# A change to a kernel

A Trainium2 kernel in raw Bass. Each change is traced through the code before it is run; then its result is given, and at the end why.

## The inputs

From the reference program:

~~~python
D_MODEL = 1024
BATCH = 1
SEQ = 1024
DEPTH = 1
CHUNK = 128
A_WIDTH = D_MODEL
A_GROUPS = 8
A_GROUP_DIM = A_WIDTH // A_GROUPS
N_HEADS = 16
HEAD_DIM = 64
B_WIDTH = N_HEADS * HEAD_DIM
DILATED_PATTERNS = ((128, 1), (512, 4), (2048, 16))
BLOCK = 128
N_BRANCHES = 2
EPS = 1e-6
NEG_INF = -1e30
IN_COLS = 3 * A_WIDTH + 4 * B_WIDTH + N_BRANCHES * D_MODEL
DEPTH_2 = 2
N_A = DEPTH_2 // 2
N_B = DEPTH_2 - N_A
EXPAND = 2
D_INNER = EXPAND * D_MODEL
SSM_HEAD_DIM = 64
SSM_HEADS = D_INNER // SSM_HEAD_DIM
N_GROUPS = 4
HEADS_PER_GROUP = SSM_HEADS // N_GROUPS
D_STATE = 128
CONV_K = 4
CONV_DIM = D_INNER + 2 * N_GROUPS * D_STATE
IN_PROJ_DIM = 2 * D_INNER + 2 * N_GROUPS * D_STATE + SSM_HEADS
DT_MIN = 0.001
DT_MAX = 0.1
SB_HEAD_DIM = 64
SB_HEADS = D_MODEL // SB_HEAD_DIM
SB_WIDTH = SB_HEADS * SB_HEAD_DIM
SB_BLOCK = 128
PLE_DIM = 256
NORM_EPS = 1e-6
_drawn_inputs = setup_inputs
def setup_inputs(seed=0):
    out = dict(first_inputs(seed))
    for name, value in second_inputs(seed + 1).items():
        if name != "x":
            out[name + "_2"] = value
    return out
def setup_inputs(seed=0):
    import zlib
    import numpy as np
    out = dict(_drawn_inputs(seed))
    spreads = {}
    factors = {'g_v': 6.271,
     'm_conv_b_2': 5.911,
     'kv_norm_2': 4.08,
     'k_norm_2': 8.0,
     's_norm_2': 4.242,
     'q_norm_2': 8.0,
     'ple_norm_2': 5.928}
    for name, (base, spread) in spreads.items():
        noise = np.random.default_rng([zlib.crc32(name.encode()), seed]).standard_normal(out[name].shape)
        drawn = base * np.exp(spread * noise) if base else spread * noise
        out[name] = __import__('jax').numpy.asarray(drawn.astype(out[name].dtype))
    for name, factor in factors.items():
        out[name] = (out[name] * factor).astype(out[name].dtype)
    return out
~~~

## The kernel

This version passes the check below. Parts that the changes do not touch are left out, as marked.

~~~python
from contextlib import ExitStack
import numpy as np
import concourse.bass as bass
from concourse import mybir
F32 = mybir.dt.float32
F32R = mybir.dt.float32r
ALU = mybir.AluOpType
ACT = mybir.ActivationFunctionType
P = 128
S = 1024
DM = 1024
KT = DM // P
NC = S // P
# ... lines 14 to 18 left out
NEG = -1e30
GROUPS = 4
# ... lines 21 to 32 left out
VEC, N_VEC = {}, 0
# ... lines 34 to 38 left out
class Kernel:
    def __init__(self, nc, ctx, io):
        self.nc, self.io = nc, io
        self.taken = []
        def sb(name, shape, dt=F32):
            return ctx.enter_context(nc.sbuf_tensor(name, shape, dt))
# ... lines 45 to 60 left out
        def sem(name):
            self.taken.append(self.nc.alloc_semaphore(prefix + name))
            return self.taken[-1]
# ... lines 64 to 82 left out
    def split_lo(self, dve, lap, s):
        dve.wait_ge(self.w_hi, 2 * lap + (s + 1))
        dve.tensor_tensor(self.wlo[:, s, :, :], self.wraw[:, s, :, :],
                          self.whi[:, s, :, :].bitcast(F32), ALU.subtract).then_inc(self.w_lo, 1)
# ... lines 87 to 104 left out
    def tile_lo(self, dve, xlo, xhi, src, k, gain, hi_done, done):
        dve.wait_ge(hi_done, k + 1)
        high = xhi[:, k, :].bitcast(F32)
        if gain is None:
            dve.tensor_tensor(xlo[:, k, :], src[:, k, :], high, ALU.subtract).then_inc(done, 1)
        else:
            dve.scalar_tensor_tensor(xlo[:, k, :], src[:, k, :], self.gain(gain, k), high,
                                     ALU.mult, ALU.subtract).then_inc(done, 1)
# ... lines 113 to 143 left out
    def norm_root(self, act, sums, features, sums_done, root_done):
        act.wait_ge(sums_done, 1)
        act.activation(self.root[:, :], sums[:, 0:NC], ACT.Sqrt, scale=1.0 / features,
                       bias=self.eps[:, 0:1]).then_inc(root_done, 1)
# ... lines 148 to 164 left out
        sem = K.semaphores("v_")
# ... lines 166 to 287 left out
def stage_ug(K, D, xhi, xlo, vN, yhi, ylo):
    nc, io, n0 = K.nc, K.io, FIRST["ug"]
    with ExitStack() as ctx:
        sem = K.semaphores("ug_")
# ... lines 292 to 299 left out
        ws_land, bs_land, select_go = sem("ws_land"), sem("bs_land"), sem("select_go")
        wm_done, v_scaled, mix, biased, uy, y_done = sem("wm"), sem("vs"), sem("mix"), sem("biased"), sem("uy"), sem("y")
        y_hi, y_lo = sem("y_hi"), sem("y_lo")
        with nc.Block() as block:
# ... lines 304 to 307 left out
            def _(pool):
                pool.sem_inc(wm_done, 1)
                with pool.Fori(0, KT) as g:
# ... lines 311 to 316 left out
                    pool.sem_inc(select_go, 1)
                    pool.affine_select(out=wm[:, :], in_=ws[:, :], compare_op=ALU.is_ge, fill=0.0, base=0,
# ... lines 319 to 354 left out
            def _(dve):
# ... lines 356 to 360 left out
                def group(g, last=False):
                    gv = K.vec[:, bass.ds(g + VEC["g_v"], 1)]
# ... lines 363 to 381 left out
                    dve.tensor_tensor(ylo[:, g, :], y, yhi[:, g, :].bitcast(F32), ALU.subtract).then_inc(y_lo, 1)
# ... lines 383 to 391 left out
        sem = K.semaphores("pa_")
# ... lines 393 to 462 left out
def stage_attention(K, D, xhi, xlo, stack, out, y_first):
# ... lines 464 to 467 left out
    with ExitStack() as ctx:
        sem = K.semaphores(name + "_")
        sb = lambda n, shape: ctx.enter_context(nc.sbuf_tensor(f"{name}_{n}", shape, F32))
# ... lines 471 to 485 left out
        bias = sb("bias", [P, 2, S])
# ... lines 487 to 492 left out
        qk, biased, ex = sem("qk"), sem("biased"), sem("ex")
# ... lines 494 to 500 left out
        with nc.Block() as block:
            @block.sync
            def _(sp):
                for h in range(2):
                    sp.dma_start(bias[:, h, :], io["alibi"][h, :, :]).then_inc(b_land[h], 16)
                def pair(p):
                    for c in range(4):
# ... lines 508 to 510 left out
                        if c % 2 == 1:
                            h = c // 2
                            sp.wait_ge(biased, 16 * p + (8 * h + 8 + 1))
                            sp.dma_start(bias[:, h, :], io["alibi"][2 * p + (2 + h), :, :]).then_inc(b_land[h], 16)
# ... lines 515 to 524 left out
            def _(pool):
# ... lines 526 to 531 left out
                def low_k(p, q):
# ... lines 533 to 535 left out
                    for h in range(2):
                        rows_h = slice(HD * h, HD * h + HD)
                        pool.tensor_tensor(k_low[rows_h, h, :], kT[rows_h, :],
                                           stack[rows_h, q, 2 + h, :].bitcast(F32), ALU.subtract).then_inc(k_lo, 1)
# ... lines 540 to 662 left out
            def _(act):
# ... lines 664 to 684 left out
                def weights(p, r):
# ... lines 686 to 689 left out
                    act.activation(row, row, ACT.Exp, scale=-1.0,
                                   bias=stat[:, r:r + 1], accum_out=rsum[:, r:r + 1]).then_inc(ex, 1)
# ... lines 692 to 740 left out
            def _(dve):
# ... lines 742 to 754 left out
                def low_q(p, q, h):
                    dve.wait_ge(q_hi, p + 1)
                    rows_h = slice(HD * h, HD * h + HD)
                    dve.tensor_tensor(stack[HD - HD * h:P - HD * h, q, h, :], qT[rows_h, :],
                                      stack[rows_h, q, h, :].bitcast(F32), ALU.subtract).then_inc(q_lo, 1)
                def add_bias(p, r):
# ... lines 761 to 768 left out
                    dve.tensor_tensor_reduce(rows[:, ROW_AT[r]:ROW_AT[r] + n], scores[:, 0:n], bias[:, h, S - n:S],
                                             -1.0, 3e38, ALU.add, ALU.min, stat[:, r:r + 1]).then_inc(biased, 1)
                def normalise(p, r):
                    h, i = ROWS[r]
                    dve.wait_ge(ex, 16 * p + (r + 1))
# ... lines 774 to 777 left out
                def low_v(p, q, g):
                    dve.wait_ge(v_hi, 2 * p + (g + 1))
                    v = pV[:, :].rearrange("p (c d) -> p c d", d=P)
                    dve.tensor_tensor(v0[:, 4 * g:4 * g + 4, HD:P], v[:, :, 0:HD],
                                      v0[:, 4 * g:4 * g + 4, 0:HD].bitcast(F32), ALU.subtract)
                    dve.tensor_tensor(v1[:, q, 4 * g:4 * g + 4, 0:HD], v[:, :, HD:P],
                                      v1[:, q, 4 * g:4 * g + 4, HD:P].bitcast(F32), ALU.subtract).then_inc(v_lo, 1)
                def low_weights(p, u, g):
# ... lines 786 to 788 left out
                    dve.tensor_tensor(w_low[:, n % 2, 0:cols], turned[n % 2][:, 0:cols],
                                      w_high[:, n % 2, 0:cols].bitcast(F32), ALU.subtract).then_inc(t_lo, 1)
# ... lines 791 to 839 left out
        sem = K.semaphores("pb_")
# ... lines 841 to 907 left out
        sem = K.semaphores(name + "_")
# ... lines 909 to 964 left out
SH = 32
GH = SH // GROUPS
SD = 64
GC = GH * SD
# ... lines 969 to 973 left out
def stage_dt(K, x_sb, f_sb, xhi, xlo, dt, dte, acum, e_acum, e_end, acum_dram):
    nc, io = K.nc, K.io
    with ExitStack() as ctx:
        sem = K.semaphores("dt_")
        sb = lambda n, shape, dt=F32: ctx.enter_context(nc.sbuf_tensor("dt_" + n, shape, dt))
# ... lines 979 to 985 left out
        head = sb("head", [P, 2, SH])
        expA = sb("expA", [P, SH])
        rows = sb("rows", [SH, S])
        W = NC * SH
# ... lines 990 to 998 left out
        all_blocks = lambda t: t.unsqueeze(1).to_broadcast([P, NC, SH])
        with nc.Block() as block:
# ... lines 1001 to 1010 left out
            def _(pe):
# ... lines 1012 to 1025 left out
                for c in range(NC):
                    last = pe.transpose(pN[:, c * SH:c * SH + SH], rows[:, c * P:c * P + P], K.ident[0:SH, 0:SH])
# ... lines 1028 to 1031 left out
                for c in range(NC):
                    last = pe.matmul(D[0:SH, c * P:c * P + P], dA[:, c * SH:c * SH + SH], tri[:, :],
# ... lines 1034 to 1038 left out
            def _(act):
                act.wait_ge(landed, 48)
                K.norm_root(act, sums, DM, sums_done, root_done)
                act.activation(hi[:, :, :], raw[:, :, :], ACT.Copy).then_inc(h_done, 1)
                act.activation(expA[:, :], head[:, 1, :], ACT.Exp).then_inc(a_step, 1)
                for k in range(KT):
                    act.wait_ge(f_done, k + 1)
                    K.tile_hi(act, xhi, f_sb, k, "m_norm", x_hi)
                    K.square(act, f_sb[:, k, :], k, sq_done, acc_done)
                K.norm_root(act, sums, DM, sums2, root2)
                act.wait_ge(mm, 1)
                act.activation(rows[:, :], D[0:SH, :], ACT.Copy).then_inc(copied, 1)
                act.wait_ge(v_step, 2)
                act.activation(e[:, :], v[:, :], ACT.Abs).then_inc(a_step, 1)
                act.wait_ge(a_step, 2)
                act.activation(e[:, :], e[:, :], ACT.Exp, scale=-1.0).then_inc(a_step, 1)
                act.wait_ge(a_step, 3)
                act.activation(l[:, :], e[:, :], ACT.Ln, bias=K.ones[:, 0:1]).then_inc(a_step, 1)
                act.wait_ge(t_step, 2)
                act.activation(rows[:, :], D[0:SH, :], ACT.Copy).then_inc(copied, 1)
                act.wait_ge(v_step, 11)
                act.activation(e_acum[:, :], acum[:, :], ACT.Exp).then_inc(a_step, 1)
                act.activation(dte[:, :], dte[:, :], ACT.Exp).then_inc(a_step, 1)
                act.wait_ge(v_step, 12)
                act.activation(e_end[:, :], end[:, :], ACT.Exp).then_inc(a_step, 1)
            @block.vector
            def _(dve):
                dve.wait_ge(h_done, 1)
                dve.tensor_tensor(lo[:, :, :], raw[:, :, :], hi[:, :, :].bitcast(F32), ALU.subtract).then_inc(l_done, 1)
                K.norm_recip(dve, root_done, rtok_done)
                K.norm_copy(dve, spread, spread_done, r_done)
                for k in range(KT + 1):
                    if k < KT:
                        dve.scalar_tensor_tensor(f_sb[:, k, :], x_sb[:, k, :], K.gain("g_final", k), K.R[:, :],
                                                 ALU.mult, ALU.mult).then_inc(f_done, 1)
                    if k >= 1:
                        dve.wait_ge(f_done, k)
                        K.tile_lo(dve, xlo, xhi, f_sb, k - 1, "m_norm", x_hi, x_lo)
                dve.wait_ge(f_done, KT)
                K.norm_recip(dve, root2, rtok2)
                steps = [0]
                def step(ins):
                    steps[0] += 1
                    ins.then_inc(v_step, 1)
                    dve.wait_ge(v_step, steps[0])
                dve.wait_ge(t_step, 1)
                step(dve.tensor_tensor(by_head(v[:, :]), by_head(pN[:, 0:W]),
                                       K.rtok[:, :].unsqueeze(2).to_broadcast([P, NC, SH]), ALU.mult))
                dve.wait_ge(landed, 48)
                step(dve.tensor_tensor(by_head(v[:, :]), by_head(v[:, :]), all_blocks(head[:, 0, :]), ALU.add))
                K.norm_copy(dve, spread, spread2, r2)
                dve.wait_ge(a_step, 4)
                step(dve.tensor_scalar(d[:, :], e[:, :], 1.0, None, ALU.add))
                step(dve.tensor_scalar(d[:, :], d[:, :], -1.0, 1e-30, ALU.add, ALU.add))
                step(dve.reciprocal(r[:, :], d[:, :]))
                step(dve.scalar_tensor_tensor(l[:, :], l[:, :], 1e-30, r[:, :], ALU.add, ALU.mult))
                step(dve.tensor_tensor(l[:, :], l[:, :], e[:, :], ALU.mult))
                step(dve.scalar_tensor_tensor(dt[:, :], v[:, :], 0.0, l[:, :], ALU.max, ALU.add))
                step(dve.scalar_tensor_tensor(by_head(dA[:, :]), by_head(dt[:, :]), -1.0, all_blocks(expA[:, :]),
                                              ALU.mult, ALU.mult))
                dve.wait_ge(t_step, 3)
                step(dve.tensor_copy(acum[:, :], pA[:, 0:W]))
                step(dve.tensor_tensor(dte[:, :], pA[:, W:2 * W], acum[:, :], ALU.subtract))
# ... lines 1102 to 1107 stand in the diff
def stage_ssm(K, xhi, xlo, f_sb, dt, dte, acum, e_acum, e_end, acum_dram):
    nc, io, n0 = K.nc, K.io, FIRST["ssm"]
    with ExitStack() as ctx:
        sem = K.semaphores("ssm_")
        sb = lambda n, shape, dt=F32: ctx.enter_context(nc.sbuf_tensor("ssm_" + n, shape, dt))
        D = ctx.enter_context(nc.psum_tensor("ssm_D", [P, S], F32))
        pX = ctx.enter_context(nc.psum_tensor("ssm_pX", [P, H], F32))
        pCB = ctx.enter_context(nc.psum_tensor("ssm_pCB", [P, H], F32))
        pY = ctx.enter_context(nc.psum_tensor("ssm_pY", [P, S], F32))
        pS = ctx.enter_context(nc.psum_tensor("ssm_pS", [P, H], F32))
        pT = ctx.enter_context(nc.psum_tensor("ssm_pT", [P, H], F32))
        spaces = [D[:, 0:H], D[:, H:S], pX[:, :], pT[:, :], pS[:, :]]
        BANK_OF = (0, 1, 2, 3, 4, 2, 3, 0, 1, 2, 3, 0, 1, 2, 3, 4)
        banks = [spaces[b] for b in BANK_OF]
        LAST_USE = [max([e for e in range(o) if BANK_OF[e] == BANK_OF[o]], default=None) for o in range(2 * KT)]
        BC = sb("BC", [P, 2, S])
        xs = sb("xs", [P, GT, S])
        with ExitStack() as shared:
            scratch = shared.enter_context(nc.sbuf_tensor("ssm_scratch", [P, GT, S], F32))
        yhi = sb("yhi", [P, GT, S], F32R)
        xd_odd = scratch[:, GT - 1, :]
        with ExitStack() as shared:
            z = shared.enter_context(nc.sbuf_tensor("ssm_z", [P, GT, S], F32))
        ylo = sb("ylo", [P, GT, S], F32R)
        cb = sb("cb", [P, 2, 2, P])
        state, decayed = sb("state", [P, GC]), sb("decayed", [P, GC])
        y_sb = sb("y_sb", [P, GC])
        u = K.sq
        E = [K.sq[:, s, :].rearrange("p (h l) -> p h l", h=GH) for s in range(2)]
        x_dt, x_dte = [t[:, 0:GC] for t in (K.acc[:, :], xd_odd)], [t[:, GC:2 * GC] for t in (K.acc[:, :], xd_odd)]
        tmp = K.sq[:, 1, :]
# ... lines 1139 to 1145 stand in the diff
        silu, yz, y_hi, y_lo = sem("silu"), sem("yz"), sem("y_hi"), sem("y_lo")
        sq_done, acc_done = sem("sq"), sem("acc")
        sums_done, root_done, rtok_done = sem("sums"), sem("root"), sem("rtok")
        spread_done, r_done, scaled = sem("spread"), sem("r"), sem("scaled")
        Rg = K.acc
        def heads(t, c, g, width):
            return t[:, bass.ds(8 * g + c * SH, GH)].unsqueeze(2).to_broadcast([P, GH, width])
        with nc.Block() as block:
            @block.sync
            def _(sp):
                def group(g):
                    def load(m):
                        n = GROUP_TILES * g + (n0 + m)
                        sp.wait_ge(K.w_lo, n + 1)
                        K.load_weight(sp, n + 2, m % 2)
                    def row(c):
                        if c == 0:
                            sp.wait_ge(cv_d, 18 * g + 18)
                        if c >= 2:
                            sp.wait_ge(s2, 8 * g + (c - 1))
                        sp.dma_start(E[c % 2], acum_dram[c, bass.ds(8 * g, GH), :]
                                     .partition_broadcast(P)).then_inc(row_land[c % 2], 16)
                    for m in range(7):
                        load(m)
                    for c in range(NC):
                        row(c)
                        if c % 2 == 1:
                            load(7 + c // 2)
                    for m in range(11, 14):
                        load(m)
                with sp.Fori(0, GROUPS) as g:
                    group(g)
            @block.tensor
            def _(pe):
                def units(g, c, a, b):
                    for q in range(a, b):
                        half, k = q // KT, q % KT
                        if q == 0:
                            pe.wait_ge(K.w_lo, GROUP_TILES * g + (n0 + c + 1))
                        if k == 0:
                            pe.wait_ge(evac, OUTS * g + (2 * c + half + 1))
                        last = K.products(pe, D[:, half * H:half * H + H], c % 2, k, k, xhi, xlo, half,
                                          k == 0, k == KT - 1)
                        if k == KT - 1:
                            last.then_inc(dn, 1)
                def turn_in(g, c):
                    cols = slice(c * P, c * P + P)
                    if c == 0:
                        pe.wait_ge(cv_s, 6 * g + 6)
                    pe.wait_ge(xd, 8 * g + (c + 1))
                    pe.wait_ge(cb_copy, 8 * g + (c + 1))
                    for k in range(GT):
                        pe.transpose(pX[:, k * P:k * P + P], xs[:, k, cols], K.ident[:, :])
                    pe.transpose(pCB[:, P:2 * P], BC[:, 0, cols], K.ident[:, :])
                    pe.matmul(pCB[:, 0:P], BC[:, 0, cols], BC[:, 1, cols], start=True, stop=True).then_inc(s1, 1)
                def products(g, c):
                    pe.wait_ge(st_done, 9 * g + (c + 1))
                    pe.wait_ge(y_done, 8 * g + (c + 1))
                    pe.matmul(pY[:, 0:H], BC[:, 1, c * P:c * P + P], state[:, :], start=True, stop=True)
                    pe.wait_ge(xd, 8 * g + (c + 2))
                    pe.wait_ge(cb_copy, 8 * g + (c + 2))
                    pe.matmul(pS[:, :], cb[:, c % 2, 1, :], x_dte[c % 2], start=True, stop=True).then_inc(ps_done, 1)
                    pe.wait_ge(weighted, 8 * g + (c + 1))
                    for h in range(GH):
                        last = pe.matmul(pY[:, H + h * SD:H + h * SD + SD], E[c % 2][:, h, :],
# ... lines 1211 to 1238 left out
                    def out_products(o, k):
                        j, half = o // 2, o % 2
                        return K.products(pe, banks[o], j // 2 % 2, 4 * (j % 2) + k, k, yhi, ylo, half,
                                          k == 0, k == GT - 1)
                    pe.wait_ge(K.w_lo, GROUP_TILES * g + (n0 + 11))
                    pe.wait_ge(xd, 8 * g + 9)
                    pe.wait_ge(y_turned, 8 * g + 9)
                    for o in (2, 3, 0, 1):
                        if o < 2:
                            pe.wait_ge(evac, OUTS * g + (20 + o + 1))
                        for k in range(GT - 1):
                            if o == 2:
                                pe.wait_ge(y_lo, 4 * g + (k + 1))
                            out_products(o, k)
                    pe.wait_ge(y_lo, 4 * g + 4)
                    for o in range(4):
                        out_products(o, GT - 1).then_inc(dn, 1)
                    pe.wait_ge(K.w_lo, GROUP_TILES * g + (n0 + 12))
                    pe.wait_ge(st_done, 9 * g + 9)
                    for k in range(GT):
                        last = out_products(4, k)
                    last.then_inc(dn, 1)
                    pe.wait_ge(acc_done, 3 * g + 3)
                    K.norm_sums(pe, pCB, sums_done)
                    K.norm_spread(pe, pY, rtok_done, g + 1, spread_done)
                    for o in range(5, 2 * KT):
                        if o % 4 == 0:
                            pe.wait_ge(K.w_lo, GROUP_TILES * g + (n0 + 11 + o // 4))
                        pe.wait_ge(evac, OUTS * g + (20 + LAST_USE[o] + 3))
                        for k in range(GT):
                            last = out_products(o, k)
                        last.then_inc(dn, 1)
                with pe.Fori(0, GROUPS) as g:
                    group(g)
            @block.scalar
            def _(act):
                def split(g, m, outs):
                    act.wait_ge(dn, OUTS * g + outs)
                    K.split_hi(act, 7 * g + (n0 // 2 + m // 2), m % 2)
                def conv_tile(c, g):
                    return (BC[:, c, :], 16 + 4 * c + g) if c < 2 else (xs[:, c - 2, :], 4 * g + (c - 2))
                def group(g):
                    for c in range(6):
                        dst, t = conv_tile(c, g)
                        act.wait_ge(evac, OUTS * g + (2 * c + 4))
                        act.activation(dst, u[:, c % 2, :], ACT.Identity,
                                       scale=K.vec[:, bass.ds(4 * t + (VEC["conv_w"] + 3), 1)],
                                       bias=K.vec[:, bass.ds(t + VEC["conv_b"], 1)]).then_inc(cv_a, 1)
                        split(g, c + 2, 2 * c + 2)
                        act.wait_ge(cv_d, 18 * g + (3 * c + 3))
                        act.activation(dst, dst, ACT.Silu).then_inc(cv_s, 1)
                    def silu_z(zt):
                        act.wait_ge(evac, OUTS * g + (12 + 2 * zt + 4))
                        act.activation(z[:, zt, :], z[:, zt, :], ACT.Silu).then_inc(silu, 1)
                        split(g, 8 + zt, 14 + 2 * zt)
                    silu_z(0)
                    q = Z_FIRST
                    for slot in range(10):
                        if slot < 8:
                            c = slot
                            act.wait_ge(s1, 8 * g + (c + 1))
                            if c >= 2:
# ... lines 1301 to 1308 stand in the diff
                    def high_y(k, cols):
                        act.sem_inc(high_go, 1)
                        return act.activation(yhi[:, k, cols], xs[:, k, cols], ACT.Copy,
                                              scale=K.vec[:, bass.ds(4 * g + (VEC["y_norm"] + k), 1)])
                    def square_y(k):
                        if k >= 2:
                            act.wait_ge(acc_done, 3 * g + 1)
                        act.activation(K.sq[:, k % 2, :], xs[:, k, :], ACT.Square).then_inc(sq_done, 1)
                    for k in range(GT - 1):
                        act.wait_ge(yz_early, 3 * g + (k + 1))
                        high_y(k, slice(0, Y_EARLY)).then_inc(y_hi_early, 1)
                    for k in range(GT - 1):
                        act.wait_ge(yz, 4 * g + (k + 1))
                        high_y(k, slice(Y_EARLY, S)).then_inc(y_hi, 1)
                    square_y(0)
                    square_y(1)
                    silu_z(GT - 1)
                    square_y(2)
                    act.wait_ge(yz, 4 * g + GT)
                    high_y(GT - 1, slice(0, S)).then_inc(y_hi, 1)
                    square_y(GT - 1)
                    act.wait_ge(sums_done, g + 1)
                    act.activation(K.root[:, :], pCB[:, 0:NC], ACT.Sqrt, scale=1.0 / GC,
                                   bias=K.eps[:, 0:1]).then_inc(root_done, 1)
                    for m in range(4):
                        split(g, 12 + m, 24 + 4 * m)
                act.sem_inc(cb_copy, 1)
                with act.Fori(0, GROUPS) as g:
                    group(g)
            @block.vector
            def _(dve):
                def split(g, m):
                    K.split_lo(dve, 7 * g + (n0 // 2 + m // 2), m % 2)
                def scale(g, o, dst, half):
                    cols = slice(half * H, half * H + H)
                    dve.wait_ge(dn, OUTS * g + (o + 1))
                    dve.tensor_tensor(dst[:, cols], D[:, cols], K.R[:, cols], ALU.mult).then_inc(evac, 1)
                def block_work(g, c):
                    pXh = pX[:, :].rearrange("p (h d) -> p h d", h=GH)
                    dve.wait_ge(s1, 8 * g + (c + 1))
                    dve.tensor_tensor(x_dt[c % 2].rearrange("p (h d) -> p h d", h=GH), pXh, heads(dt, c, g, SD),
                                      ALU.mult)
# ... lines 1351 to 1357 stand in the diff
                def finish(g, c):
                    y3 = y_sb[:, :].rearrange("p (h d) -> p h d", h=GH)
                    dve.wait_ge(ps_done, 8 * g + (c + 1))
                    dve.wait_ge(st_decay, 8 * g + (c + 1))
                    dve.tensor_tensor(state[:, :], decayed[:, :], pS[:, :], ALU.add).then_inc(st_done, 1)
                    dve.wait_ge(s2, 8 * g + (c + 1))
                    if c >= 1:
                        dve.wait_ge(s3, 8 * g + c)
                    dve.tensor_tensor(y3, pY[:, 0:H].rearrange("p (h d) -> p h d", h=GH),
                                      heads(e_acum, c, g, SD), ALU.mult).then_inc(y_inter, 1)
                    dve.wait_ge(y_inter, 8 * g + (c + 1))
                    dve.tensor_tensor(y_sb[:, :], y_sb[:, :], pY[:, H:S], ALU.add).then_inc(y_done, 1)
                def skip(g, c):
                    cols = slice(c * P, c * P + P)
                    dve.wait_ge(s3, 8 * g + (c + 1))
                    for k in range(GT):
                        last = dve.scalar_tensor_tensor(xs[:, k, cols], xs[:, k, cols],
                                                        K.vec[:, bass.ds(4 * g + (VEC["d_skip"] + k), 1)],
                                                        pT[:, k * P:k * P + P], ALU.mult, ALU.add)
                    last.then_inc(y_turned, 1)
                def group(g):
                    for c in range(6):
                        dst, t = (BC[:, c, :], 16 + 4 * c + g) if c < 2 else (xs[:, c - 2, :], 4 * g + (c - 2))
                        for half in range(2):
                            scale(g, 2 * c + half, u[:, c % 2, :], half)
                        dve.wait_ge(cv_a, 6 * g + (c + 1))
                        for tap in range(3):
                            lag = 3 - tap
                            w = K.vec[:, bass.ds(4 * t + (VEC["conv_w"] + tap), 1)]
                            dve.scalar_tensor_tensor(dst[:, lag:S], u[:, c % 2, 0:S - lag], w, dst[:, lag:S],
                                                     ALU.mult, ALU.add).then_inc(cv_d, 1)
                            dve.wait_ge(cv_d, 18 * g + (3 * c + tap + 1))
                        split(g, c + 2)
                    def scale_z(o):
                        scale(g, 12 + o, z[:, o // 2, :], o % 2)
                        if o % 2 == 1:
                            split(g, 8 + o // 2)
                    def gate_y(k, cols):
                        dve.wait_ge(silu, 4 * g + (k + 1))
                        return dve.tensor_tensor(xs[:, k, cols], xs[:, k, cols], z[:, k, cols], ALU.mult)
                    def low_y(k, cols):
                        return dve.scalar_tensor_tensor(ylo[:, k, cols], xs[:, k, cols],
                                                        K.vec[:, bass.ds(4 * g + (VEC["y_norm"] + k), 1)],
                                                        yhi[:, k, cols].bitcast(F32), ALU.mult, ALU.subtract)
                    dve.memset(state[:, :], 0.0).then_inc(st_done, 1)
                    scale_z(0)
                    scale_z(1)
                    block_work(g, 0)
                    weigh(g, 0)
                    q = Z_FIRST
                    for slot in range(10):
                        if 1 <= slot <= 8:
                            if slot < 8:
                                block_work(g, slot)
                            finish(g, slot - 1)
                            if slot < 8:
                                weigh(g, slot)
                        q_old, q = q, q + sum(Z_UNITS[slot])
                        if q // 8 > q_old // 8:
                            scale_z(q // 8 - 1)
                        if slot >= 2:
                            skip(g, slot - 2)
                        if slot == 7:
                            dve.wait_ge(y_turned, 8 * g + 7)
                            for k in range(GT - 1):
                                gate_y(k, slice(0, Y_EARLY)).then_inc(yz_early, 1)
                        if slot == 8:
                            for k in range(GT - 1):
                                dve.wait_ge(y_hi_early, 3 * g + (k + 1))
                                low_y(k, slice(0, Y_EARLY))
                    late = slice(Y_EARLY, S)
                    dve.wait_ge(y_turned, 8 * g + 9)
                    for k in range(GT - 1):
                        gate_y(k, late).then_inc(yz, 1)
                    scale_z(6)
                    for k in range(GT - 1):
                        dve.wait_ge(y_hi, 4 * g + (k + 1))
                        low_y(k, late).then_inc(y_lo, 1)
                    scale_z(7)
                    dve.wait_ge(sq_done, 4 * g + 2)
                    dve.tensor_tensor(K.acc[:, :], K.sq[:, 0, :], K.sq[:, 1, :], ALU.add).then_inc(acc_done, 1)
                    gate_y(GT - 1, slice(0, S)).then_inc(yz, 1)
                    dve.wait_ge(acc_done, 3 * g + 1)
                    dve.wait_ge(sq_done, 4 * g + 3)
                    dve.tensor_tensor(K.acc[:, :], K.acc[:, :], K.sq[:, 0, :], ALU.add).then_inc(acc_done, 1)
                    dve.wait_ge(y_hi, 4 * g + GT)
                    low_y(GT - 1, slice(0, S)).then_inc(y_lo, 1)
                    dve.wait_ge(acc_done, 3 * g + 2)
                    dve.wait_ge(sq_done, 4 * g + 4)
                    dve.tensor_tensor(K.acc[:, :], K.acc[:, :], K.sq[:, 1, :], ALU.add).then_inc(acc_done, 1)
                    dve.wait_ge(root_done, g + 1)
                    dve.reciprocal(K.rtok[:, :], K.root[:, :]).then_inc(rtok_done, 1)
                    dve.wait_ge(rtok_done, g + 1)
                    dve.wait_ge(spread_done, g + 1)
                    dve.tensor_copy(Rg[:, :], pY[:, :]).then_inc(r_done, 1)
                    dve.wait_ge(r_done, g + 1)
                    for j in range(KT):
                        for half in range(2):
                            cols = slice(half * H, half * H + H)
                            dve.wait_ge(dn, OUTS * g + (20 + 2 * j + half + 1))
                            dve.tensor_tensor(tmp[:, cols], banks[2 * j + half], Rg[:, cols],
                                              ALU.mult).then_inc(evac, 1)
                            dve.wait_ge(evac, OUTS * g + (20 + 2 * j + half + 3))
                            dve.tensor_tensor(f_sb[:, j, cols], f_sb[:, j, cols], tmp[:, cols], ALU.add).then_inc(scaled, 1)
                        if j % 2 == 1:
                            split(g, 12 + j // 2)
                        dve.wait_ge(scaled, 16 * g + (2 * j + 2))
                dve.sem_inc(evac, 2)
                for q in (xd, y_done, y_turned):
                    dve.sem_inc(q, 1)
                with dve.Fori(0, GROUPS) as g:
                    group(g)
            @block.gpsimd
            def _(pool):
                def group(g):
                    for c in range(NC):
                        pool.wait_ge(st_done, 9 * g + (c + 1))
                        pool.tensor_tensor(decayed[:, :].rearrange("p (h d) -> p h d", h=GH),
# ... lines 1476 to 1486 stand in the diff
AUX_SLOT = dict(k_square=5, k_sum=6, k_turn0=7, k_turn1=8, k_back0=9, k_back1=10, v_turn0=12,
                v_turn1=13, k_parts=11, k_low=17, q_parts=16, q_square=16, q_sum=17)
def stage_stick(K, xhi, xlo, f_sb, f_dram, stack, out):
    nc, io = K.nc, K.io
    name = "stick"
    n0 = FIRST[name]
    TK, TV, TQ, TG = range(4)
    with ExitStack() as ctx:
        sem = K.semaphores(name + "_")
        sb = lambda n, shape: ctx.enter_context(nc.sbuf_tensor(f"{name}_{n}", shape, F32))
        ps = lambda n, cols: ctx.enter_context(nc.psum_tensor(f"{name}_{n}", [P, cols], F32))
        D = ps("D", S)
        scores = ps("scores", S)
        turned = [ps(f"turned{b}", H) for b in range(2)]
        pO = ps("pO", H)
        pV = ps("pV", H)
        gT, y_sb = sb("gT", [P, 2, S]), sb("y", [P, S])
        qT = sb("qT", [P, S])
        v0 = ctx.enter_context(nc.sbuf_tensor("stick_v0", [P, NC, P], F32R))
        v1 = ctx.enter_context(nc.sbuf_tensor("stick_v1", [P, 2, NC, P], F32R))
        w_high = ctx.enter_context(nc.sbuf_tensor("stick_w_high", [P, 2, H], F32R))
        w_low = ctx.enter_context(nc.sbuf_tensor("stick_w_low", [P, 2, H], F32R))
        part = sb("part", [P, 2 * P])
        k_low = ctx.enter_context(nc.sbuf_tensor("stick_k_low", [P, 2, S], F32R))
        zeroed = sem("zeroed")
        vT = K.acc
        keep = sb("keep", [P, 2, S + 1])
        rows = sb("rows", [P, ROW_COLS])
        k_root, k_inv = sb("k_root", [P, 16]), sb("k_inv", [P, 16])
        q_root, q_inv = sb("q_root", [P, 16]), sb("q_inv", [P, 16])
        q_pos, q_neg = sb("q_pos", [P, 2, 16]), sb("q_neg", [P, 2, 16])
        gains = sb("gains", [P, 1])
        select = sb("select", [P, 2])
        raw_mask = K.sq[:, 1, 0:P]
        identr = ctx.enter_context(nc.sbuf_tensor("stick_identr", [P, P], F32R))
        maskr = ctx.enter_context(nc.sbuf_tensor("stick_maskr", [P, P], F32R))
        kT = K.sq[:, 0, :]
        kRaw, square, kN = K.sq[:, 0, :], K.sq[:, 1, :], K.sq[:, 1, :]
        dn, evac = sem("dn"), sem("evac")
        v_turn, v_hi, v_lo = sem("v_turn"), sem("v_hi"), sem("v_lo")
        qk, sig, scan, ex = sem("qk"), sem("sig"), sem("scan"), sem("ex")
        kept = sem("kept")
        squared, summed, rooted, k_ready, q_ready = sem("squared"), sem("summed"), sem("rooted"), sem("k_ready"), sem("q_ready")
        k_turn, kn_done, k_back, k_done = sem("k_turn"), sem("kn_done"), sem("k_back"), sem("k_done")
        landed, masks, w_gain, recip = sem("landed"), sem("masks"), sem("w_gain"), sem("recip")
        turn, t_hi, t_lo, pv = sem("turn"), sem("t_hi"), sem("t_lo"), sem("pv")
        y_part, y_add, y_out, silu, gated = sem("y_part"), sem("y_add"), sem("y_out"), sem("silu"), sem("gated")
        x_hi, x_lo, sums_done, root_done = sem("x_hi"), sem("x_lo"), sem("sums"), sem("root")
        rtok_done, spread_done, r_done = sem("rtok"), sem("spread"), sem("r")
        f_stored, reloaded = sem("f_stored"), sem("reloaded")
        q_hi, q_lo, k_hi, k_lo, stacked = sem("q_hi"), sem("q_lo"), sem("k_hi"), sem("k_lo"), sem("stacked")
        y_left, y_free, dma_go = sem("y_left"), sem("y_free"), sem("dma_go")
        with nc.Block() as block:
            @block.sync
            def _(sp):
                sp.dma_start(select[:, :], io["select"][:, :]).then_inc(landed, 16)
                sp.dma_start(raw_mask, io["strict"][:, :]).then_inc(landed, 16)
                sp.dma_start(f_dram, f_sb[:, :, :]).then_inc(f_stored, 16)
                def pair(p):
                    for c in range(4):
                        n = 4 * p + (n0 + 4 + c)
                        sp.wait_ge(K.w_lo, n + 1)
# ... lines 1549 to 1559 left out
            def _(pe):
# ... lines 1561 to 1625 left out
                def turn_weights(p, u, g):
                    n = U_BEFORE[u] + g
                    pe.wait_ge(ex, 16 * p + (2 * u + 4))
# ... lines 1629 to 1688 left out
            def _(act):
# ... lines 1690 to 1709 left out
                def root_of(p, which):
                    act.wait_ge(summed, 2 * p + (which + 1))
                    act.activation((q_root if which else k_root)[:, :], pV[:, 0:16], ACT.Sqrt, scale=1.0 / HD,
                                   bias=K.eps[:, 0:1]).then_inc(rooted, 1)
# ... lines 1714 to 1740 left out
                def weights(p, q, r):
# ... lines 1742 to 1746 left out
                    act.wait_ge(ex, 16 * p + (r + 1))
# ... lines 1748 to 1806 left out
            def _(dve):
# ... lines 1808 to 1825 left out
                def low_v(p, q, g):
                    dve.wait_ge(v_hi, 2 * p + (g + 1))
                    v = pV[:, :].rearrange("p (c d) -> p c d", d=P)
                    dve.tensor_tensor(v0[:, 4 * g:4 * g + 4, HD:P], v[:, :, 0:HD],
                                      v0[:, 4 * g:4 * g + 4, 0:HD].bitcast(F32), ALU.subtract)
                    dve.tensor_tensor(v1[:, q, 4 * g:4 * g + 4, 0:HD], v[:, :, HD:P],
                                      v1[:, q, 4 * g:4 * g + 4, HD:P].bitcast(F32), ALU.subtract).then_inc(v_lo, 1)
                def low_weights(p, u, g):
# ... lines 1834 to 1836 left out
                    dve.tensor_tensor(w_low[:, n % 2, 0:cols], turned[n % 2][:, 0:cols],
                                      w_high[:, n % 2, 0:cols].bitcast(F32), ALU.subtract).then_inc(t_lo, 1)
# ... lines 1839 to 1861 left out
                def low_q(p, q, h):
                    dve.wait_ge(q_hi, p + 1)
                    rows_h = slice(HD * h, HD * h + HD)
                    dve.tensor_tensor(stack[HD - HD * h:P - HD * h, q, h, :], qT[rows_h, :],
                                      stack[rows_h, q, h, :].bitcast(F32), ALU.subtract).then_inc(q_lo, 1)
# ... lines 1867 to 1934 left out
            def _(pool):
# ... lines 1936 to 1942 left out
                def weigh(p, r):
# ... lines 1944 to 1948 left out
                    pool.tensor_tensor(row, row,
                                       keep[:, r % 2, S - n + 1:S + 1], ALU.mult).then_inc(ex, 1)
# ... lines 1951 to 1956 left out
                def low_k(p, q):
# ... lines 1958 to 1960 left out
                    for h in range(2):
                        rows_h = slice(HD * h, HD * h + HD)
                        pool.tensor_tensor(k_low[rows_h, h, :], kT[rows_h, :],
                                           stack[rows_h, q, 2 + h, :].bitcast(F32), ALU.subtract).then_inc(k_lo, 1)
# ... lines 1965 to 1996 left out
                pool.sem_inc(ex, 2)
# ... lines 1998 to 2009 left out
def alibi_table():
# ... lines 2011 to 2017 left out
    return np.where(count > 0, table, NEG).astype(np.float32)
# ... lines 2019 to 2023 left out
def stage_ple(K, layer, xhi, xlo, f_sb, unused, squared, out=None):
# ... lines 2025 to 2027 left out
    with ExitStack() as ctx:
        sem = K.semaphores(name + "_")
        sb = lambda n, shape, dt=F32: ctx.enter_context(nc.sbuf_tensor(f"{name}_{n}", shape, dt))
# ... lines 2031 to 2045 left out
        with nc.Block() as block:
# ... lines 2047 to 2118 left out
            def _(dve):
# ... lines 2120 to 2122 left out
                dve.tensor_tensor(p_lo[:, :, :], p_raw[:, :, :], p_hi[:, :, :].bitcast(F32), ALU.subtract).then_inc(p_lows, 1)
                dve.tensor_tensor(w_lo[:, :, :, :], w_raw[:, :, :, :], w_hi[:, :, :, :].bitcast(F32),
                                  ALU.subtract).then_inc(p_lows, 1)
# ... lines 2126 to 2146 left out
def bass_program(nc, io, out):
    with ExitStack() as ctx:
        K = Kernel(nc, ctx, io)
        def tensors(stack, *names, dt=F32):
            return [stack.enter_context(nc.sbuf_tensor(n, [P, KT, S], dt)) for n in names]
# ... lines 2152 to 2154 left out
        acum_dram = nc.dram_tensor("acum_rows", (NC, SH, P), F32, kind="Internal").ap()
        x_dram = io["xT"].rearrange("(k p) t -> p k t", p=P)
        ctx.callback(K.clear_semaphores)
        with ExitStack() as b1:
# ... lines 2159 to 2161 left out
            with ExitStack() as b2:
# ... lines 2163 to 2178 left out
                with ExitStack() as b3:
                    heads = [b3.enter_context(nc.sbuf_tensor("heads_" + n, [P, NC * SH], F32))
                             for n in ("dt", "dte", "acum", "e_acum", "e_end")]
                    with ExitStack() as b4:
# ... lines 2183 to 2185 left out
                        stage_dt(K, x1, f_sb, xhi, xlo, *heads, acum_dram)
                    K.clear_semaphores()
                    stage_ssm(K, xhi, xlo, f_sb, *heads, acum_dram)
                with nc.sbuf_tensor("ple_in", [P, 4, S], F32) as unused:
# ... lines 2190 to 2196 left out
def kernel(**inputs):
# ... lines 2198 to 2219 left out
    w_dt[:, :SH] = m_in[:, -SH:]
# ... lines 2221 to 2237 left out
    arrays = {
# ... lines 2239 to 2241 left out
        "strict": np.where(np.tril(np.ones((P, P)), -1) > 0, 0.0, NEG).astype(np.float32),
# ... lines 2243 to 2257 left out
~~~

## The check

Each version is built for the chip and then run in the instruction-level simulator with its race detector on. The run must end, and the outputs must be finite and agree with the reference within bounds. A version can fail by a data race, a semaphore race, a deadlock, NaN or inf, wrong values, a read of memory that it has not written, or a refusal by the build. The simulator fills memory that was never written with NaN and refuses most reads of bytes that still belong to an earlier tile.

## Change 1, to the kernel above

~~~diff
--- before.py
+++ after.py
@@ -1102,6 +1102,7 @@
                 dve.tensor_copy(end[:, :], pA[:, W:2 * W]).then_inc(v_step, 1)
                 dve.wait_ge(a_step, 6)
                 dve.tensor_tensor(dte[:, :], dte[:, :], dt[:, :], ALU.mult)
+                dve.tensor_scalar(acum[:, :], acum[:, :], -1.0, None, ALU.mult)
             @block.gpsimd
             def _(pool):
                 K.sum_squares(pool, KT, sq_done, acc_done)
@@ -1139,7 +1140,7 @@
         dn, evac = sem("dn"), sem("evac")
         cv_a, cv_d, cv_s = sem("cv_a"), sem("cv_d"), sem("cv_s")
         row_land = [sem("row0"), sem("row1")]
-        seg, sel, ex, weighted, select_go = sem("seg"), sem("sel"), sem("ex"), sem("weighted"), sem("select_go")
+        sel, ex, weighted, select_go = sem("sel"), sem("ex"), sem("weighted"), sem("select_go")
         s1, ps_done, s2, s3, cb_copy, xd = sem("s1"), sem("ps"), sem("s2"), sem("s3"), sem("cb_copy"), sem("xd")
         y_inter, y_done, st_decay, st_done, y_turned = sem("y_inter"), sem("y_done"), sem("st_decay"), sem("st_done"), sem("y_turned")
         yz_early, y_hi_early, high_go = sem("yz_early"), sem("y_hi_early"), sem("high_go")
@@ -1301,8 +1302,11 @@
                                 act.wait_ge(s2, 8 * g + (c - 1))
                             act.activation(cb[:, c % 2, :, :], pCB[:, 0:2 * P].rearrange("p (a b) -> p a b", a=2),
                                            ACT.Copy).then_inc(cb_copy, 1)
-                            act.wait_ge(sel, 8 * g + (c + 1))
-                            act.activation(E[c % 2], E[c % 2], ACT.Exp).then_inc(ex, 1)
+                            act.wait_ge(row_land[c % 2], 64 * g + (16 * (c // 2) + 16))
+                            for h in range(GH):
+                                last = act.activation(E[c % 2][:, h, :], E[c % 2][:, h, :], ACT.Exp,
+                                                      bias=acum[:, bass.ds(8 * g + (c * SH + h), 1)])
+                            last.then_inc(ex, 1)
                         q_old, q = q, q + sum(Z_UNITS[slot])
                         if q // 16 > q_old // 16:
                             silu_z(q // 16 - 1)
@@ -1351,7 +1355,7 @@
                     dve.tensor_tensor(x_dte[c % 2].rearrange("p (h d) -> p h d", h=GH), pXh, heads(dte, c, g, SD),
                                       ALU.mult).then_inc(xd, 1)
                 def weigh(g, c):
-                    dve.wait_ge(ex, 8 * g + (c + 1))
+                    dve.wait_ge(sel, 8 * g + (c + 1))
                     dve.wait_ge(cb_copy, 8 * g + (c + 2))
                     dve.tensor_tensor(E[c % 2], E[c % 2], cb[:, c % 2, 0, :].unsqueeze(1).to_broadcast([P, GH, P]),
                                       ALU.mult).then_inc(weighted, 1)
@@ -1476,11 +1480,9 @@
                                            state[:, :].rearrange("p (h d) -> p h d", h=GH),
                                            heads(e_end, c, g, SD), ALU.mult).then_inc(st_decay, 1)
                         for b in ([0, 1] if c == 0 else [c + 1] if c + 1 < NC else []):
-                            pool.wait_ge(row_land[b % 2], 64 * g + (16 * (b // 2) + 16))
-                            pool.tensor_tensor(E[b % 2], E[b % 2], heads(acum, b, g, P), ALU.subtract).then_inc(seg, 1)
-                            pool.wait_ge(seg, 8 * g + (b + 1))
+                            pool.wait_ge(ex, 8 * g + (b + 1))
                             pool.sem_inc(select_go, 1)
-                            pool.affine_select(out=E[b % 2], in_=E[b % 2], compare_op=ALU.is_ge, fill=NEG, base=0,
+                            pool.affine_select(out=E[b % 2], in_=E[b % 2], compare_op=ALU.is_ge, fill=0.0, base=0,
                                                pattern=[[0, GH], [1, P]], channel_multiplier=-1).then_inc(sel, 1)
                 with pool.Fori(0, GROUPS) as g:
                     group(g)
~~~

### Trace

1. The diff, in order.
 - `stage_dt`, vector queue: adds an in-place `tensor_scalar` that negates `acum` (fp32 SBUF, [128, 256]) after the `dte` multiply.
 - `stage_ssm`: semaphore `seg` is removed.
 - Scalar queue: the wait on `sel` and one Exp over `E[c % 2]` become a wait on `row_land[c % 2]` and eight Exps, one per head, with a [P,1] bias from `acum`. Only the last increments `ex`.
 - `weigh` waits `sel` instead of `ex`.
 - Pool: the `row_land` wait, the subtract of `heads(acum, b, g, P)` and the `seg` wait go. It waits `ex`, then `affine_select` fills 0.0 instead of `NEG`.

2. Is `acum` still being read as a positive quantity when it is negated? `v_step` counts: scaled v 1, bias 2, four steps on d, r and l 3-6, l times e 7, dt 8, dA 9, acum 10, dte 11. Scalar waits `v_step` 11, then reads `acum` for `e_acum` (`a_step` 5) and exponentiates `dte` (`a_step` 6). Vector's own reader, `pA[:, W:2 * W]` minus `acum`, was waited for by `step`. The negate stands behind `dve.wait_ge(a_step, 6)`. Increments 1-4 are expA, Abs, Exp and Ln. The later e_end Exp is behind the other two on a strict FIFO queue. Both scalar reads are therefore finished.

3. Do the DRAM rows change sign? The printed transfer into `rows` is `act.activation(rows[:, :], D[0:SH, :], ACT.Copy)` after `t_step` 2, and that D comes from `dA` times `tri`, not from `acum`. The store to `acum_dram` is in left-out lines. From the printed source, the rows keep their negative cumulative sums.

4. Is the new vector operation legal and visible later? `tensor_scalar(..., -1.0, None, ALU.mult)` has the form of the printed one-op add on `d`. Its neighbour writes `dte`, a different buffer. Input and output coincide exactly, so the split of an access over two ports does not make one element feed another. It has no increment, and its reader is in the next stage, past the end of this Block and `K.clear_semaphores()`. The neighbouring `dte` result crosses by that same boundary. The body of that boundary is not printed.

5. Does negated `acum` damage another reader in `stage_ssm`? Printed readers are only the removed pool subtract and the new bias. `e_acum`, `e_end`, `dt` and `dte` are separate tensors. Tensor lines 1211-1238 are left out.

6. Bias shape and index: `acum[:, bass.ds(8 * g + (c * SH + h), 1)]` is [128,1]. For g=0, c=0, h=0 it is column 0. For g=1, c=3, h=5 it is 8+96+5=109. For the last it is 24+224+7=255, inside 256 columns. The old `heads` covered 8g+32c to +7, the same columns. Scale is 1, so the value is row[l] plus (-acum[s]), the same difference as before. A dynamic [P,1] bias is already used by the convolution activation.

7. Removed pool wait on `row_land`: who now orders the DMA before the first access? Scalar does: c=0 and 1 wait 64g+16, c=2 and 3 wait 64g+32, c=6 and 7 wait 64g+64. Four DMAs of 16 per parity give 64 per group. Could two loads of one parity mix counts? Row c waits `s2` 8g+(c-1), which follows products of block c-2. Those need `weighted`, hence `sel`, hence `ex`, hence the full landing of c-2. The count cannot be filled by a partly landed pair.

8. Queue chain over E, now DMA, scalar, pool, vector, tensor. Scalar's eight in-place Exps touch disjoint head slices, and `last.then_inc(ex, 1)` fires after the other seven by FIFO order. Pool waits `ex` 8g+(b+1), vector waits `sel` 8g+(c+1), and tensor waits `weighted`. For b=0, 3, 7 in g=0 the thresholds are 1, 4, 8, with one increment per block each. No edge is missing.

9. Cycle question: pool at c=0 issues its decay, then waits `ex` 1 and 2. Scalar slot 1 needs `s1` 2. `turn_in(1)` needs `xd` 2 (seed plus block 0) and `cb_copy` 2. If `products(0)` stands ahead of it, that needs `weighted` 1, from `sel` 1, already issued. At c=3 pool awaits `ex` 5: scalar slot 4 needs `s1` 5 and `s2` 3. `products(3)` may stand ahead, needing `weighted` 4, whose `sel` 4 came in iteration 2, and `st_done` 4, already met. `finish(3)` uses `st_decay` 4, issued before the pool wait. At c=6 it awaits `ex` 8; at c=7 there is no select. The printed waits form no cycle.

10. Does scalar later overwrite K.sq while pool selects? `square_y(0)` follows waits on `yz`, issued after `y_turned` 8g+9. That follows every `weigh`, and each `weigh` has waited `sel`. The reuse is ordered. The `cb` reuse still goes through `s2`.

11. Values on the kept side: select keeps `l - p >= 0` by `[1, P]` and multiplier -1. There acum falls with l, because `dA` is dt times -expA, so the exponent is at most about 0. Fill 0.0 after Exp equals the old exp(-1e30). The final weights agree.

12. Values on the discarded side: earlier, `NEG` replaced them before Exp. Now Exp runs first. For l < s the exponent is row[l]-acum[s] = the sum of dt times expA over l+1..s, positive, up to 127 terms. fp32 Exp overflows above about 88.7, so an average dt times expA of 0.70 is enough. `DT_MAX` is 0.1, and the softplus also carries a projected term. The draw of the A parameter is left out, but a rate of 7 or more with dt near 0.1 reaches 89, and 16 gives about 203. With 32 heads and eight blocks, some entry passing the bound is likely. The Trainium skill's ScalarE page says that +Inf inputs get per-function results; nothing in the instruction clamps to a finite value here.

13. Does select remove the infinity? It substitutes the fill rather than multiplying, so `weigh` and the output would probably see 0.0. The Exp result itself, written to SBUF by scalar, still holds inf before pool runs. The outcome counts inf on the way as well as in an output.

14. Weighing: synchronization, indices and signs hold on printed lines. The one fault is Exp applied to the unmasked triangle, first met in the first block where a fast-decaying head crosses 88.7. It depends on the undisplayed A draw and on the finiteness check covering intermediates. The forecast is inf from the per-head Exp, with a pass as the alternative if the range stays low or only outputs are examined.

Verdict before the run: it produces NaN or inf (chance of passing: 36 in 100).

### Result

The version produced NaN or inf.

~~~text
NonfiniteError: dt.float32@sq_set+128:[[2048, 128], [1, 128]]_acted has 2725 nonfinite elements, 16.632080078125%
~~~

## Trying a fix

Step 12 found the overflow. `sq_set+128` with `[[2048, 128], [1, 128]]` is likely head 1 of `E[0]` in `K.sq`; 2725 of its 16384 Exp results are nonfinite. The repair must put the NEG mask back between the landed row and Exp, while the bias keeps replacing the subtract.

~~~diff
--- before.py
+++ after.py
@@ -1303,5 +1303,5 @@
                             act.activation(cb[:, c % 2, :, :], pCB[:, 0:2 * P].rearrange("p (a b) -> p a b", a=2),
                                            ACT.Copy).then_inc(cb_copy, 1)
-                            act.wait_ge(row_land[c % 2], 64 * g + (16 * (c // 2) + 16))
+                            act.wait_ge(sel, 8 * g + (c + 1))
                             for h in range(GH):
                                 last = act.activation(E[c % 2][:, h, :], E[c % 2][:, h, :], ACT.Exp,
@@ -1356,5 +1356,5 @@
                                       ALU.mult).then_inc(xd, 1)
                 def weigh(g, c):
-                    dve.wait_ge(sel, 8 * g + (c + 1))
+                    dve.wait_ge(ex, 8 * g + (c + 1))
                     dve.wait_ge(cb_copy, 8 * g + (c + 2))
                     dve.tensor_tensor(E[c % 2], E[c % 2], cb[:, c % 2, 0, :].unsqueeze(1).to_broadcast([P, GH, P]),
@@ -1481,7 +1481,7 @@
                                            heads(e_end, c, g, SD), ALU.mult).then_inc(st_decay, 1)
                         for b in ([0, 1] if c == 0 else [c + 1] if c + 1 < NC else []):
-                            pool.wait_ge(ex, 8 * g + (b + 1))
+                            pool.wait_ge(row_land[b % 2], 64 * g + (16 * (b // 2) + 16))
                             pool.sem_inc(select_go, 1)
-                            pool.affine_select(out=E[b % 2], in_=E[b % 2], compare_op=ALU.is_ge, fill=0.0, base=0,
+                            pool.affine_select(out=E[b % 2], in_=E[b % 2], compare_op=ALU.is_ge, fill=NEG, base=0,
                                                pattern=[[0, GH], [1, P]], channel_multiplier=-1).then_inc(sel, 1)
                 with pool.Fori(0, GROUPS) as g:
~~~

Discarded entries reach Exp as -1e30 plus a finite bias and give 0; kept exponents stay at or below about 0. The chain becomes row_land, sel, ex, weighted, with the counts of the passing kernel and only the subtract and `seg` gone. The remaining risk is a fault that the early stop hid: an unprinted reader of the negated `acum`. It does not look likely, so a pass is expected. Chance of passing: 90 in 100.

The patched version passed the check.

The pass confirms that masking with `NEG` before Exp removes the nonfinite values, and that no hidden fault in the negated `acum` or its crossing of the stage boundary fails the check; the patched version was not run on a chip. The patch cures the fault. It gives up only the place of the select after Exp; the negation, the bias, and the removal of the subtract and `seg` stay. The three hunks were tested together.

## Why change 1 failed

The rule comes from the message: the check counts nonfinite elements in what an activation writes, so an intermediate has to be finite as well as the outputs. In the kernel before the change, `fill=NEG` ahead of the Exp protected these lines.

The same large inputs would reach Exp on a chip. If `affine_select` replaces the elements outright, the infinities never reach `weigh`, so harm on a chip is not settled.

The trace in hindsight. The forecast was right, and for the real cause. Step 12 decided it. The result settles its doubt about the undisplayed A draw: the rates are large enough. It also settles step 14's doubt, since an intermediate is examined and not only the outputs. Step 13's replacement by the fill after Exp stays an assumption about `affine_select`. Steps 3 and 5 leaned on left-out lines; the patched version keeps the negated `acum` and the bias, and its pass bears those steps out.

To carry over. When a causal mask moves from before an Exp to after it, bound the exponent on the discarded triangle as well. A later fill does not stop the Exp from writing inf there, and this check examines that write.
